# A change to a kernel

A Trainium2 kernel in raw Bass for eight cores. Each change is traced through the code before it is run; then its result is given, and at the end why.

## The inputs

From the reference program:

~~~python
D_MODEL = 1024
BATCH = 16
SEQ = 2048
DEPTH = 2
N_META = 16
BLOCK = 128
PAD_FRONT = BLOCK - N_META
ATT_HEADS = 8
ATT_KV_HEADS = 2
ATT_HEAD_DIM = 64
ATT_WIDTH = ATT_HEADS * ATT_HEAD_DIM
ATT_KV_WIDTH = ATT_KV_HEADS * ATT_HEAD_DIM
WINDOW = 128
N_BUCKETS = 32
MAX_EXACT = N_BUCKETS // 2
MAX_DISTANCE = 128
RET_HEADS = 4
RET_HEAD_DIM = 128
RET_WIDTH = RET_HEADS * RET_HEAD_DIM
ROT_BASE = 10000.0
CONV_WIDTH = 512
CONV_K = 3
N_BRANCH = 3
BRANCH_WIDTH = 512
SPLITS = (ATT_WIDTH, ATT_KV_WIDTH, ATT_KV_WIDTH, ATT_WIDTH,
          RET_WIDTH, RET_WIDTH, RET_WIDTH, RET_WIDTH,
          CONV_WIDTH, CONV_WIDTH, CONV_WIDTH, CONV_WIDTH,
          N_BRANCH * D_MODEL)
PROJ_WIDTH = 8448
RMS_EPS = 1e-6
GN_EPS = 1e-6
NEG_INF = -1e30
kernel_name = "hybrid_gated_swa_retention_shortconv"
def setup_inputs(seed: int = 0) -> dict:
    key = jax.random.key(seed)
    ks = jax.random.split(key, 10)
    f32 = jnp.float32
    x = jax.random.normal(ks[0], (BATCH, SEQ, D_MODEL), f32)
    meta_tokens = jax.random.normal(ks[1], (N_META, D_MODEL), f32)
    rel_bias = 0.1 * jax.random.normal(ks[2], (N_BUCKETS, ATT_HEADS), f32)
    norm_pre = 1.0 + 0.01 * jax.random.normal(ks[3], (DEPTH, D_MODEL), f32)
    w_in = jax.random.normal(ks[4], (DEPTH, D_MODEL, PROJ_WIDTH), f32) * (D_MODEL ** -0.5)
    conv_w = jax.random.normal(ks[5], (DEPTH, CONV_K, CONV_WIDTH), f32) * (CONV_K ** -0.5)
    attn_sinks = 0.5 * jax.random.normal(ks[6], (DEPTH, ATT_HEADS), f32)
    w_branch = jax.random.normal(ks[7], (DEPTH, N_BRANCH, BRANCH_WIDTH, D_MODEL), f32) * (BRANCH_WIDTH ** -0.5)
    w_out = jax.random.normal(ks[8], (DEPTH, D_MODEL, D_MODEL), f32) * (D_MODEL ** -0.5)
    norm_post = 1.0 + 0.01 * jax.random.normal(ks[9], (DEPTH, D_MODEL), f32)
    return {"x": x, "meta_tokens": meta_tokens, "rel_bias": rel_bias, "norm_pre": norm_pre,
            "w_in": w_in, "conv_w": conv_w, "attn_sinks": attn_sinks, "w_branch": w_branch,
            "w_out": w_out, "norm_post": norm_post}
~~~

## The kernel

This version passes the check below. Parts that the changes do not touch are left out, as marked.

~~~python
import math
from contextlib import ExitStack
import numpy as np
import concourse.bass as bass
import concourse.mybir as mybir
from concourse.bass_utils import run_bass_kernel_spmd
F32 = mybir.dt.float32
BF16 = mybir.dt.bfloat16
I32 = mybir.dt.int32
ALU = mybir.AluOpType
AF = mybir.ActivationFunctionType
AX = mybir.AxisListType
D = 1024
NM = 16
NEG = -1.0e30
RMS_EPS = 1e-6
GN_EPS = 1e-6
N_CORES = 8
NB = 4
CW = NB * 128
LG = [math.log1p(-(2.0 ** (-5.0 - h))) for h in range(4)]
G128 = [math.exp(128.0 * g) for g in LG]
GMETA = [math.exp((NM - 128.0) * g) for g in LG]
def t5_bucket_np(d):
    d = np.asarray(d)
    n = np.maximum(d, 0)
    nf = np.maximum(n, 1).astype(np.float32)
    large = 16 + (np.log(nf / np.float32(16)) / np.float32(math.log(128 / 16)) * np.float32(16)).astype(np.int32)
    large = np.minimum(large, 31)
    return np.where(n < 16, n, large)
def bucket_runs():
    bk = t5_bucket_np(np.arange(128))
    runs = []
    d = 16
    while d < 128:
        e = d
        while e + 1 < 128 and bk[e + 1] == bk[d]:
            e += 1
        runs.append((int(bk[d]), d, e))
        d = e + 1
    return runs
# ... lines 42 to 61 left out
def _cols(a, n):
    return list(range(a, a + n))
def weight_tiles():
    out = [("akv", _cols(512, 256))]
    for i in range(2):
        cols = []
        for t in (2 * i, 2 * i + 1):
            cols += _cols(t * 64, 64) + _cols((4 + t) * 64, 64)
        out.append(("aq%d" % i, cols))
    for nm, base in (("rk", 1792), ("rq", 1280), ("ag", 768), ("rg", 2816), ("cc", 3840), ("cx", 4352),
                     ("cg", 4864), ("cb", 3328)):
        for i in range(2):
            out.append(("%s%d" % (nm, i), _cols(base + 256 * i, 256)))
    out.append(("rv", _cols(2304, 512)))
    for d in range(8):
        cols = []
        for g in range(3):
            cols += _cols(5376 + g * 1024 + d * 128, 128)
        out.append(("m%d" % d, cols))
    return out
def tile_plan():
    plan = {}
    off = 0
    for nm, cols in weight_tiles():
        plan[nm] = (8, len(cols), off)
        off += 8 * 128 * len(cols)
    for d in range(8):
        plan["b%d" % d] = (12, 128, off)
# ... lines 90 to 99 left out
        for nm, cols in weight_tiles():
# ... lines 101 to 108 left out
            t = w_out[l][:, h * 512:(h + 1) * 512].reshape(8, 128, n)
            out[l, off:off + 8 * 128 * n] = t.transpose(1, 0, 2).ravel()
    return out
class Chunk:
    def __init__(self, i, l, s, k, meta, full):
        self.i, self.l, self.s, self.k, self.meta, self.full = i, l, s, k, meta, full
        self.W = NM if meta else CW
        self.nb = 1 if meta else NB
        self.T = NM if meta else 128
def make_chunks(nseq, nck, depth):
    metas, reals = [], []
    i = 0
    for l in range(depth):
        metas.append(Chunk(i, l, None, -1, True, l < depth - 1))
        i += 1
        for s in range(nseq):
            for k in range(nck):
                c = Chunk(i, l, s, k, False, True)
                c.prev = metas[l] if k == 0 else reals[-1]
                c.r = len(reals)
                reals.append(c)
                i += 1
    return metas, reals
G_ORDER = (2, 0, 1)
P1 = ([("k", 0), ("v", 0)] + [("q", t) for t in range(4)] + [("rk", t) for t in range(4)]
      + [("rv", b) for b in range(NB)] + [("rq", t) for t in range(4)])
GATES = ([("ag", t) for t in range(4)] + [("rg", t) for t in range(4)]
         + [("cg", t) for t in range(4)] + [("cb", t) for t in range(4)]
         + [(n, t) for t in range(4) for n in ("cc", "cx")])
LAG = {'xl': 18.06,
       'nsq': 6.0,
       'nrs': 5.99,
       'nmul': 2.6,
       'nstep': 3.76,
       'nT': 0.24,
# ... lines 144 to 150 left out
       'ms2': 0.2,
       'zrs': 0.25,
       'rstep': 0.2,
       'zrstep': 0.2,
       'sk': 0.5,
       'zf': 1.95,
       'zstep': 0.72,
       'za': 0.1,
# ... lines 159 to 177 left out
RSQRT = 8
S_AT = [-0.58, 3.65, 6.51, 12.54, 17.84, 23.61, 33.74, 39.04]
KV_AT = [1.18, 6.25, 24.69, 25.17]
RS_AT = [2.5, 5.0, 8.0, 10.08]
RFIN_AT = [-0.32, 2.32, 3.64, 8.61]
FIRST = {'S': [15.76, 18.29, 20.99, 23.5, 26.0, 31.0, 35.16, 35.65],
# ... lines 184 to 187 left out
def tile_of(nm, t):
    if nm in ("k", "v"):
# ... lines 190 to 200 left out
    return "%s%d" % (nm, t // 2)
def spread(a, b, first=0.0, last=1.0):
    n = len(a)
    at = [(i, 0, j) for j, i in enumerate(range(n))]
    at += [(n * (first + (last - first) * (j + 0.5) / len(b)), 1, j) for j in range(len(b))]
    return [(a if w == 0 else b)[j] for _, w, j in sorted(at)]
def period_units(cur, old):
# ... lines 208 to 221 left out
def groups_of(unit):
    return 0.5 if unit[1] == "br" else 1.0
def make_order(metas, reals):
    jobs = []
    tiles = []
    uses = {}
    starts = [0.0]
    def put(pos, kind, c, a=None):
        jobs.append((pos, len(jobs), kind, c, a))
    def norm(c, p, lead, q, step):
        for b in range(c.nb):
            put(p + b * 0.01, "xl", c, b)
            put(p + lead + b, "nsq", c, b)
        for k in range(RSQRT + 1):
            put(q - LAG["nrs"] + k * LAG["rstep"], "nrs", c, k)
        for b in range(c.nb):
            put(q + b * step - LAG["nmul"], "nmul", c, b)
            put(q + b * step, "nT", c, b)
            put(q + b * step + .1, "hTe", c, b)
    def project(p, nm, t, c):
        if nm in ("rq", "q", "ag", "rg", "cg", "cb", "m") and not c.full:
            return False
        if nm == "v":
            put(p, "pv", c)
# ... lines 246 to 250 left out
        else:
# ... lines 252 to 272 left out
            elif nm == "m":
                put(p + .1, "tme", c, t)
        return True
    def merge(p, nm, t, c):
        if nm == "br":
# ... lines 278 to 280 left out
            if g == G_ORDER[1]:
                put(p + LAG["ms1"], "ms1", c, d)
            if g == G_ORDER[2]:
                put(p + LAG["ms2"], "ms2", c, d)
        else:
            b, h = t
            put(p, "o", c, t)
            put(p + .1, "ze", c, t)
            put(p + .2, "zq", c, t)
            if h == 1 and (b % 2 == 1 or b == c.nb - 1):
                bs = [b - 1, b] if b % 2 else [b]
                for j, e in enumerate(bs):
                    put(p - LAG["xrl"] + .1 * j, "xrl", c, e)
                for k in range(RSQRT + 1):
                    put(p + LAG["zrs"] + k * LAG["zrstep"], "zrs", c, (bs[0], k))
                for j, e in enumerate(bs):
                    for f in range(2):
                        q = p + LAG["zf"] + LAG["zstep"] * (2 * j + f)
                        put(q, "zf", c, (e, f))
                        put(q + LAG["za"], "za", c, (e, f))
                    put(p + LAG["xst"] + j, "xst", c, e)
    for i in range(len(reals) + 1):
        cur = reals[i] if i < len(reals) else None
        old = reals[i - 1] if i else None
        units = period_units(cur, old)
        base = starts[-1]
        starts.append(base + sum(groups_of(x) for x in units))
        if cur is not None:
            lead = [metas[cur.l]] if cur.s == 0 and cur.k == 0 else []
# ... lines 310 to 325 left out
        at = {}
        after = base
        for w, nm, t, c in units:
# ... lines 329 to 333 left out
            key = (c.r, tile_of(nm, t))
            if key not in uses:
                uses[key] = [p - .6, p]
                tiles.append((c.l, c.r) + key[1:])
            for e in grp:
                q = p - .5 if e.meta else p
                if w == "P" or nm == "m":
                    project(q, nm, t, e)
                elif e.full:
                    if not (nm == "o" and t[0] >= e.nb):
                        merge(q, nm, t, e)
            uses[key][1] = p + .05
        if cur is None:
            continue
        for c in lead + [cur]:
# ... lines 349 to 352 left out
            for j in range(2 * c.nb):
# ... lines 354 to 369 left out
                if g == 1:
                    q = max(p + LAG["yaT"], at[("ag", 3)] + 2.0) + .01 * b
                    put(q, "yaT", c, b)
                    put(q + .1, "yag", c, b)
        for c in lead + [cur]:
# ... lines 375 to 393 left out
            if c.full:
                z += LAG["rvs"]
                for k in range(RSQRT + 1):
                    put(z + k * LAG["rstep"], "rvs", c, k)
                z += RSQRT * LAG["rstep"]
                for b in range(c.nb):
                    q = max(z + LAG["rfin"] + RFIN_AT[b], at[("rg", 3)] + 1.6 + .01 * b)
                    put(q, "rfin", c, b)
                    put(q + LAG["yrT"], "yrT", c, b)
                    put(q + LAG["yrT"] + .1, "yrg", c, b)
        for t in range(4):
            put(at[("cx", t)] - .2, "hal", cur, t)
        if i + 1 < len(reals):
            new = reals[i + 1]
            put(at[("rq", 3)] + 1.0, "rtl", new)
            q = at[("m", (7, G_ORDER[2]))] + LAG["nT"] if old is not None else starts[-1] - 12.0
            if new.s == 0 and new.k == 0:
                put(q - LAG["xl"] - 2.0, "gpl", metas[new.l])
                put(q - 7, "gps", metas[new.l])
                norm(metas[new.l], q - LAG["xl"] - .1, 5.0, q - 4, 0.0)
            norm(new, q - LAG["xl"], LAG["nsq"], q, LAG["nstep"])
    return jobs, tiles, uses, starts
def last_state(c, reals, b):
    return (not c.meta) and b == c.nb - 1 and (c.r + 1 == len(reals) or reals[c.r + 1].k == 0)
class Slots:
    def __init__(self, order, place, n, spans):
        self.of, self.last = {}, {}
        free = [-1] * n
        ended = [None] * n
        count = [0] * n
        for x, (kind, c, a) in enumerate(order):
            if kind not in spans:
                continue
            for sub, end in enumerate(spans[kind](c, a)):
                e = place[end]
                s = min(range(n), key=lambda k: free[k])
                if free[s] >= x:
                    held = [(ended[k], free[k] - x) for k in range(n)]
# ... lines 432 to 436 left out
    def __init__(self, e, own=None):
        self.e = e
        self.past = {}
        self.own = own
        self.n = 0
    def wait_ge(self, sem, v):
        if v > self.past.get(sem.name, 0):
            self.past[sem.name] = v
            self.e.wait_ge(sem, v)
    def tick(self):
        self.n += 1
        return self.own, 1
    def now(self):
        return self.own, self.n
RING_KB = 40
BIAS_BEHIND = 4
LEAD = [0.0, []]
N_WSEM = 16
def build_program(nseq=2, nblk=16, depth=2):
    nc = bass.Bass("TRN2", target_bir_lowering=False)
    SL = nblk * 128
    nck = nblk // NB
    plan, total = tile_plan()
    def din(name, shape):
        return nc.dram_tensor(name, list(shape), F32, kind="ExternalInput").ap()
# ... lines 462 to 465 left out
    wp_h = nc.dram_tensor("w_packed", [depth, total], F32, kind="ExternalInput")
# ... lines 467 to 472 left out
    out_d = nc.dram_tensor("out", [nseq, SL, D], F32, kind="ExternalOutput").ap()
    wb_h = nc.dram_tensor("w_bf16", [depth, total], BF16)
    xs_d = nc.dram_tensor("xs", [max(depth - 1, 1), nseq, SL, D], F32).ap()
    xm_d = nc.dram_tensor("xm", [max(depth - 1, 1), NM, D], F32).ap()
    G_h = nc.dram_tensor("Gscr", [8, 384], F32)
    metas, reals = make_chunks(nseq, nck, depth)
    jobs, tiles, uses, starts = make_order(metas, reals)
    ring = RING_KB * 512
    w_off, w_free = {}, {}
# ... lines 482 to 484 left out
    for t, (l, r, nm) in enumerate(tiles):
        kc, n, _ = plan[nm]
        if head + kc * n > ring:
            head = 0
        lo, hi = head, head + kc * n
        head = hi
        over = [x for x in held if x[0] < hi and lo < x[1]]
        rest = [(max(x[0], hi), x[1], x[2]) for x in over if x[1] > hi]
        rest += [(x[0], lo, x[2]) for x in over if x[0] < lo]
        held = [x for x in held if x not in over] + rest + [(lo, hi, t)]
        w_off[t] = lo
        w_free[t] = sorted(x[2] for x in over)
        ready = max([uses[(tiles[x][1], tiles[x][2])][1] for x in w_free[t]] + [-44.5])
        pos_w = max(pos_w, ready)
        if pos_w + LEAD[0] > uses[(r, nm)][0]:
            raise RuntimeError("tile %s of chunk %d comes late: %.1f, used at %.1f" % (nm, r, pos_w, uses[(r, nm)][0]))
        LEAD[1].append(uses[(r, nm)][0] - pos_w)
        first = r % (nseq * nck) == 0 and l == 0
        jobs.append((pos_w + .01, len(jobs), "w", None, t))
        if t == BIAS_BEHIND:
            jobs.append((pos_w + .01, len(jobs), "bld", None, None))
        if first:
            jobs.append((uses[(r, nm)][0] - 2.5, len(jobs), "ws", None, t))
    names = [nm for nm, _ in weight_tiles()] + ["b%d" % d for d in range(8)] + ["o0", "o1"]
    cast = [(l, nm) for l in range(1, depth) for nm in names]
    per = nseq * nck
    for j, (l, nm) in enumerate(cast):
        lo, hi = starts[(l - 1) * per + 2], starts[l * per - 1]
        jobs.append((lo + (hi - lo) * (j % len(names)) / len(names), len(jobs), "bg", None, j))
    jobs.sort(key=lambda x: (x[0], x[1]))
    order = [(k, c, a) for _, _, k, c, a in jobs]
    rank, place = {}, {}
    many = {}
# ... lines 518 to 522 left out
    def ends(c, kind, a):
        return (kind, c.i, a)
# ... lines 525 to 527 left out
    def pj_span(c, a):
        nm, t = a
        k = pj_end[nm]
        return [ends(c, k, a if k in whole else (None if nm == "k" else t))]
    bank = Slots(order, place, 8, {
# ... lines 533 to 546 left out
        "br": lambda c, a: [ends(c, "mixe", a)],
        "o": lambda c, a: [ends(c, "zq", a)],
    })
    NF, NK, NX = 11, 15, 5
# ... lines 551 to 575 left out
    with es:
        def sb(shape, dt, name):
            return es.enter_context(nc.sbuf_tensor(name, list(shape), dt))
        def sem(name):
            return es.enter_context(nc.semaphore(name))
# ... lines 581 to 591 left out
        d_rot, d_gp, d_gq = sem("d_rot"), sem("d_gp"), sem("d_gq")
        d_rel, d_sink, d_cf, d_rotm, d_ident, d_L, d_bias, d_flip = (
            sem(n) for n in ("d_rel", "d_sink", "d_cf", "d_rotm", "d_ident", "d_L", "d_bias", "d_flip"))
        d_conv = sem("d_conv")
        ps = [es.enter_context(nc.psum_tensor("ps%d" % k, [128, 512], F32)) for k in range(8)]
# ... lines 597 to 599 left out
        bias = sb([128, 8, 256], BF16, "bias")
        sink = sb([128, depth * 8], F32, "sink")
        nsink = sb([128, depth * 8], F32, "nsink")
        wcv = sb([128, depth, 3, 4], F32, "wcv")
# ... lines 604 to 626 left out
        hb = [sb([128, D], BF16, "h%d" % k) for k in range(2)]
        junk = sb([128, D], BF16, "junk")
        fb = [sb([128, 512], F32, "f%d" % k) for k in range(NF)]
        kb = [sb([128, 512], BF16, "k%d" % k) for k in range(NK)]
        kmb = [sb([128, NM], BF16, "km%d" % k) for k in range(6)]
        Y = sb([128, 512], F32, "Y")
# ... lines 633 to 635 left out
        Lr, rbT = gpost[0:8, 512:896], gpost[0:8, 896:928]
        nst = [sb([128, 24], F32, "nst%d" % k) for k in range(2)]
        ast = [sb([128, 32], F32, "ast%d" % k) for k in range(5)]
        bst = [sb([128, 24], F32, "bst%d" % k) for k in range(2)]
        rst = [sb([128, 112], F32, "rst%d" % k) for k in range(2)]
        zst = [sb([128, 24], F32, "zst%d" % k) for k in range(2)]
        a_of = Slots(order, place, 5, {"sm": lambda c, a: [ends(c, "yae", a)]})
        n_of = Slots(order, place, 2, {"nsq": lambda c, a: [ends(c, "nmul", c.nb - 1)] if a == 0 else []})
        r_of = Slots(order, place, 2, {"bn": lambda c, a: [ends(c, "rfin", c.nb - 1)] if a == 0 else []})
        z_of = Slots(order, place, 2, {
            "zq": lambda c, a: [ends(c, "zf", (min(a[0] + 1, c.nb - 1), 1))] if a[1] == 0 and a[0] % 2 == 0 else []})
        def at(kind, c, a=None):
            return done[kind], rank[(kind, c.i if c is not None else -1, a)]
        def gone(slot):
            end = slot[1]
            return (done[end[0]], rank[end]) if end is not None else (done["nT"], 0)
        def x_gone(slot):
            s, end, n = slot
            if end is None:
                return done["nmul"], 0
            if end[0] == "xst":
                return d_xs[s], 16 * x_stores[end]
            return done[end[0]], rank[end]
# ... lines 659 to 668 left out
        def x_here(kind, c, a):
            s, n = x_loads[(kind, c.i, a)]
            return d_x[s], 16 * n
        def stored(c, b):
            s, _ = x_loads[("xrl", c.i, b)]
            return d_xs[s], 16 * x_stores[("xst", c.i, b)]
        by_key = {(c.l, c.s, c.k): c for c in metas + reals}
        last_use = {}
        for (kind, c, a) in order:
            if kind == "pj":
                last_use[((c.r if not c.meta else c.l * per), tile_of(*a))] = (kind, c, a)
            elif kind in ("pv", "prv"):
                last_use[((c.r if not c.meta else c.l * per), "akv" if kind == "pv" else "rv")] = (kind, c, a)
            elif kind in ("br", "o"):
                last_use[((c.r if not c.meta else c.l * per), tile_of(kind, a))] = (kind, c, a)
        tile_no = {(r, nm): t for t, (l, r, nm) in enumerate(tiles)}
        st_of = {}
        for t, (l, r, nm) in enumerate(tiles):
            if l == 0 and r == 0:
                st_of[(l, nm)] = len(st_of)
        cast_no = {x: j for j, x in enumerate(cast)}
        by_queue = {}
        n_queue = [0, 0]
        for n, (l, r, nm) in enumerate(tiles):
# ... lines 693 to 695 left out
        def w_there(n):
            q, j = by_queue[n]
            return (d_wc, d_w)[q][j % N_WSEM], 16 * (j // N_WSEM + 1)
        def w_here(c, nm, t=None):
            return w_there(tile_no[(c.r if not c.meta else c.l * per, tile_of(nm, t))])
        def w_view(c, nm, t=None):
            name = tile_of(nm, t)
            n = tile_no[(c.r if not c.meta else c.l * per, name)]
            kc, w, _ = plan[name]
            return wr[:, w_off[n]:w_off[n] + kc * w].rearrange("p (a b) -> p a b", a=kc)
        def buf(c, n):
            return small[n] if c.meta else big[n]
        def gate_of(c, a):
            s = (km_of if c.meta else k_of).of[("tme", c.i, a, 0)]
            return (kmb if c.meta else kb)[s[0]], s
        def hT_of(c):
            return hTm if c.meta else hT[c.r % 2]
        def k_blocks(c, b):
            if c.meta:
                return 0, NM, [(0, NM, Vxm, 0)], 128
            vx = Vx[c.r % 2]
            if c.k == 0 and b == 0:
                return 128 - NM, 128 + NM, [(0, NM, vx, 0), (NM, 128, vx, 1)], 128 - NM
            return b * 128, 256, [(0, 128, vx, b), (128, 128, vx, b + 1)], 0
        def state_of(c, b):
            if b > 0:
                s = yb_of.of[("Ybe", c.i, b - 1, 0)][0]
                return Yb[s], at("Ybe", c, b - 1)
            p = c.prev
            if p.meta:
                return Ybm, at("Ybe", p, 0)
            s = yb_of.of[("Ybe", p.i, p.nb - 1, 0)][0]
            return Yb[s], at("Ybe", p, p.nb - 1)
        def rows_of(c, b):
            return slice((c.k * NB + b) * 128, (c.k * NB + b + 1) * 128)
        def tensor_program(e):
            pe = Turn(e)
            pe.wait_ge(d_ident, 16)
            for kind, c, a in order:
# ... lines 735 to 741 left out
                elif kind == "nT":
# ... lines 743 to 745 left out
                    hh = hb[h_of.of[("nmul", c.i, a, 0)][0]]
                    pe.wait_ge(*at("nmul", c, a))
                    pe.wait_ge(*gone(slot))
                    for k in range(8):
# ... lines 750 to 891 left out
                elif kind == "rO":
# ... lines 893 to 904 left out
                    for h in range(4):
                        sl = slice(h * 128, (h + 1) * 128)
                        ins = e.matmul(ps[slot[0]][0:r, sl], lhsT=it[0:r, h * 128:h * 128 + r], rhs=vv[0:r, a, sl],
                                       start=True, stop=not cross)
                        if cross:
                            ins = e.matmul(ps[slot[0]][0:r, sl], lhsT=qq[:, h, a * 128:a * 128 + r], rhs=yb[:, sl],
                                           start=False, stop=True)
                    ins.then_inc(done["rO"], 1)
                elif kind == "yrT":
# ... lines 914 to 946 left out
                    pe.wait_ge(*at("ms2", c, 7))
                    pe.wait_ge(*w_here(c, "o", a))
                    pe.wait_ge(*gone(slot))
                    for k in range(8):
                        ins = e.matmul(ps[slot[0]][0:r, :], lhsT=x[:, k, b * 128:b * 128 + r], rhs=w[:, k, :],
                                       start=(k == 0), stop=(k == 7))
                    ins.then_inc(done["o"], 1)
        def scalar_program(e):
            act = Turn(e, chain["act"])
            for kind, c, a in order:
                if kind == "bTe":
                    slot = bank.of[("bT", -1, a, 0)]
                    act.wait_ge(*at("bT", None, a))
                    e.copy(out=bias[:, 2 * a:2 * a + 2, :].rearrange("p a b -> p (a b)"), in_=ps[slot[0]][:, :]
                           ).then_inc(done["bTe"], 1)
                elif kind == "nsq":
                    r = c.T
                    x = xb[x_of.of[("xl", c.i, a, 0)][0]]
                    s = n_of.of[("nsq", c.i, 0, 0)]
                    act.wait_ge(*x_here("xl", c, a))
                    act.wait_ge(*gone(s))
                    act.wait_ge(done["nsq"], rank[("nsq", c.i, a)] - 1)
                    e.activation(out=junk[0:r, :], in_=x[0:r, :], func=AF.Square,
                                 accum_out=nst[s[0]][0:r, a:a + 1]).then_inc(done["nsq"], 1)
                elif kind == "hTe":
                    r = c.T
# ... lines 973 to 1042 left out
                elif kind == "ex":
# ... lines 1044 to 1051 left out
                    for j in range(4):
                        ins = e.activation(out=pp[p[0]][0:r, j, 0:nk], in_=sf[j // 2][0:r, j % 2, 0:nk], func=AF.Exp,
                                           scale=-1.0, bias=st[0:r, 20 + j:21 + j])
                    ins.then_inc(done["ex"], 1)
                    act.wait_ge(*at("sk", c, a))
                    e.activation(out=st[0:r, 8:12], in_=st[0:r, 4:8], func=AF.Exp).then_inc(done["se"], 1)
                elif kind == "pte":
                    b, g = a
# ... lines 1060 to 1064 left out
                    act.wait_ge(*gone(t))
                    if c.meta or len(kbs) == 2 and kbs[0][1] == NM:
                        for i, (o, n, _, _) in enumerate(kbs):
                            src = ps[slot[0]].bitcast(BF16).rearrange("p (j i q) -> p j i q", j=4, i=2)[0:n, :, i, 0:r]
# ... lines 1069 to 1099 left out
                    slot = bank.of[("o", c.i, a, 0)]
                    f = f_of.of[(kind, c.i, a, 0)]
                    act.wait_ge(*at("o", c, a))
                    act.wait_ge(*gone(f))
                    e.copy(out=fb[f[0]][0:r, :], in_=ps[slot[0]][0:r, :]).then_inc(done["ze"], 1)
                elif kind == "zq":
                    b, h = a
                    r = c.T
                    slot = bank.of[("o", c.i, a, 0)]
                    s = z_of.of[("zq", c.i, (b - b % 2, 0), 0)]
                    act.wait_ge(*at("o", c, a))
                    act.wait_ge(*at("ze", c, a))
                    act.wait_ge(*gone(s))
                    q = 2 * (b % 2) + h
                    e.activation(out=ps[slot[0]][0:r, :], in_=ps[slot[0]][0:r, :], func=AF.Square,
                                 accum_out=zst[s[0]][0:r, q:q + 1]).then_inc(done["zq"], 1)
        def vector_program(e):
            v = Turn(e, chain["dve"])
            def rsqrt_step(k, dst, src, tmp):
                if k == 0:
                    return e.tensor_single_scalar(out=tmp.bitcast(I32), in_=src.bitcast(I32), scalar=1,
                                                  op=ALU.arith_shift_right)
                if k == 1:
                    return e.tensor_scalar(out=dst.bitcast(I32), in0=tmp.bitcast(I32), scalar1=-1.0,
                                           scalar2=1597463007.0, op0=ALU.mult, op1=ALU.add)
                if k % 3 == 2:
                    return e.tensor_tensor(out=tmp, in0=dst, in1=dst, op=ALU.mult)
                if k % 3 == 0:
                    return e.scalar_tensor_tensor(out=tmp, in0=tmp, scalar=-0.5, in1=src, op0=ALU.mult, op1=ALU.mult)
                return e.scalar_tensor_tensor(out=dst, in0=tmp, scalar=1.5, in1=dst, op0=ALU.add, op1=ALU.mult)
            v.wait_ge(d_sink, 16)
            e.tensor_scalar(out=nsink[:], in0=sink[:], scalar1=-1.0, scalar2=None, op0=ALU.mult).then_inc(*v.tick())
            e.memset(Lr, NEG).then_inc(*v.tick())
            e.memset(um[:], 0.0).then_inc(*v.tick())
# ... lines 1134 to 1145 left out
            for kind, c, a in order:
                if kind == "gps":
                    v.wait_ge(d_gp, 16 * (c.l + 1))
                    e.tensor_scalar(out=gpre[:], in0=gpre[:], scalar1=32.0, scalar2=None, op0=ALU.mult
                                    ).then_inc(done["gps"], 1)
                elif kind == "gqs":
                    v.wait_ge(d_gq, 16 * (c.l + 1))
                    e.tensor_scalar(out=gpost[:], in0=gpost[:], scalar1=32.0, scalar2=None, op0=ALU.mult
                                    ).then_inc(done["gqs"], 1)
                elif kind == "nrs":
                    r, nb = c.T, c.nb
                    st = nst[n_of.of[("nsq", c.i, 0, 0)][0]]
                    if a == 0:
                        v.wait_ge(*at("nsq", c, nb - 1))
                        ins = e.tensor_scalar(out=st[0:r, 4:4 + nb], in0=st[0:r, 0:nb], scalar1=1024.0 * RMS_EPS,
                                              scalar2=None, op0=ALU.add)
                    else:
                        v.wait_ge(*at("nrs", c, a - 1))
                        ins = rsqrt_step(a - 1, st[0:r, 8:8 + nb], st[0:r, 4:4 + nb], st[0:r, 12:12 + nb])
                    ins.then_inc(done["nrs"], 1)
                elif kind == "nmul":
                    r = c.T
                    x = xb[x_of.of[("xl", c.i, a, 0)][0]]
                    st = nst[n_of.of[("nsq", c.i, 0, 0)][0]]
                    hh = h_of.of[(kind, c.i, a, 0)]
                    v.wait_ge(*at("nrs", c, RSQRT))
                    v.wait_ge(*at("gps", metas[c.l]))
                    v.wait_ge(*gone(hh))
                    e.scalar_tensor_tensor(out=hb[hh[0]][0:r, :], in0=x[0:r, :], scalar=st[0:r, 8 + a:9 + a],
                                           in1=gpre[0:r, :], op0=ALU.mult, op1=ALU.mult).then_inc(done["nmul"], 1)
                elif kind == "rtA":
                    nm, h = a
                    n = c.W
                    slot = bank.of[("pj", c.i, a, 0)]
                    fa, fx = (f_of.of[(kind, c.i, a, x)] for x in range(2))
                    A, B = fb[fa[0]], fb[fx[0]]
# ... lines 1182 to 1194 left out
                elif kind == "rtB":
# ... lines 1196 to 1199 left out
                    A, B = (fb[f_of.of[("rtA", c.i, a, x)][0]] for x in range(2))
# ... lines 1201 to 1411 left out
                elif kind == "rvs":
# ... lines 1413 to 1421 left out
                    else:
                        v.wait_ge(*at("rvs", c, a - 1))
                        ins = rsqrt_step(a - 1, st[0:r, 48:48 + n], st[0:r, 32:32 + n], st[0:r, 64:64 + n])
                    ins.then_inc(done["rvs"], 1)
                elif kind == "rfin":
# ... lines 1427 to 1429 left out
                    y = k_of.of[(kind, c.i, a, 0)]
                    v.wait_ge(*at("rvs", c, RSQRT))
                    v.wait_ge(*gone(y))
                    for h in range(4):
# ... lines 1434 to 1451 left out
                    k, _ = gate_of(c, a)
                    v.wait_ge(*at("br", c, a))
                    v.wait_ge(*at("tme", c, a))
                    v.wait_ge(*gone(f))
                    e.scalar_tensor_tensor(out=fb[f[0]][:, 0:n], in0=k[:, 0:n], scalar=1.0, in1=ps[slot[0]][:, 0:n],
                                           op0=ALU.add, op1=ALU.mult).then_inc(done["mixe"], 1)
                elif kind == "zrs":
                    r = c.T
                    b, k = a
                    bs = [b] if b + 1 == c.nb else [b, b + 1]
                    nbb = len(bs)
                    st = zst[z_of.of[("zq", c.i, (b, 0), 0)][0]]
                    if k == 0:
                        v.wait_ge(*at("zq", c, (bs[-1], 1)))
                        sv = st[0:r, 0:2 * nbb].rearrange("p (a b) -> p a b", b=2)
                        ins = e.scalar_tensor_tensor(out=st[0:r, 4:4 + nbb].unsqueeze(2), in0=sv[:, :, 0:1],
                                                     scalar=16.0 * 1024.0 * RMS_EPS, in1=sv[:, :, 1:2],
                                                     op0=ALU.add, op1=ALU.add)
                    else:
                        v.wait_ge(*at("zrs", c, (b, k - 1)))
                        ins = rsqrt_step(k - 1, st[0:r, 8:8 + nbb], st[0:r, 4:4 + nbb], st[0:r, 12:12 + nbb])
                    ins.then_inc(done["zrs"], 1)
                elif kind == "zf":
                    b, h = a
                    r = c.T
                    z = fb[f_of.of[("ze", c.i, a, 0)][0]]
                    st = zst[z_of.of[("zq", c.i, (b - b % 2, 0), 0)][0]]
                    v.wait_ge(*at("zrs", c, (b - b % 2, RSQRT)))
                    v.wait_ge(*at("ze", c, a))
                    v.wait_ge(*at("gqs", metas[c.l]))
                    e.scalar_tensor_tensor(out=z[0:r, :], in0=z[0:r, :], scalar=st[0:r, 8 + b % 2:9 + b % 2],
                                           in1=gpost[0:r, h * 512:(h + 1) * 512], op0=ALU.mult, op1=ALU.mult
                                           ).then_inc(done["zf"], 1)
        def pool_program(e):
            pl = Turn(e, chain["pool"])
            e.dma_start(out=ident[:], in_=id_d[:, 0:128]).then_inc(d_ident, 16)
            e.dma_start(out=flip, in_=id_d[:, 128:256]).then_inc(d_flip, 16)
            for kind, c, a in order:
                if kind == "w":
                    l, r_, nm = tiles[a]
                    if not (l == 0 and r_ == 0):
                        continue
                    kc, n, off = plan[nm]
                    pl.wait_ge(*x_here("xl", reals[0], NB - 1))
                    for x in w_free[a]:
                        lk, lc, la = last_use[(tiles[x][1], tiles[x][2])]
                        pl.wait_ge(*at(lk, lc, la))
                        if tiles[x][0] == 0 and tiles[x][1] == 0:
                            j = st_of[(0, tiles[x][2])]
# ... lines 1501 to 1541 left out
                elif kind == "rtB":
# ... lines 1543 to 1546 left out
                    A, B = (fb[f_of.of[("rtA", c.i, a, x)][0]] for x in range(2))
# ... lines 1548 to 1580 left out
                elif kind == "ms1":
                    n = c.W
                    A, B = (fb[f_of.of[("mixe", c.i, (a, g), 0)][0]] for g in G_ORDER[:2])
                    pl.wait_ge(*at("mixe", c, (a, G_ORDER[1])))
                    e.tensor_tensor(out=A[:, 0:n], in0=A[:, 0:n], in1=B[:, 0:n], op=ALU.add).then_inc(done["ms1"], 1)
                elif kind == "ms2":
                    n = c.W
                    A, B = (fb[f_of.of[("mixe", c.i, (a, g), 0)][0]] for g in (G_ORDER[0], G_ORDER[2]))
# ... lines 1589 to 1596 left out
                elif kind == "za":
# ... lines 1598 to 1601 left out
                    hs = slice(h * 512, (h + 1) * 512)
                    pl.wait_ge(*at("zf", c, a))
                    pl.wait_ge(*x_here("xrl", c, b))
                    e.tensor_tensor(out=x[0:r, hs], in0=z[0:r, :], in1=x[0:r, hs], op=ALU.add).then_inc(done["za"], 1)
        def sync_program(e):
            sp = Turn(e)
            e.dma_start(out=rbT, in_=relb_d.rearrange("b h -> h b")).then_inc(d_rel, 16)
            e.dma_start(out=sink[:], in_=sinks_d.rearrange("l h -> (l h)").rearrange("(o n) -> o n", o=1)
                        .broadcast_to([128, depth * 8])).then_inc(d_sink, 16)
            for kind, c, a in order:
                if kind == "once":
# ... lines 1613 to 1615 left out
                elif kind == "Lst":
                    sp.wait_ge(*at("row", None))
                    e.dma_start(out=bass.AP(G_h, 0, [[384, 8], [1, 384]]), in_=Lr).then_inc(d_L, 16)
                elif kind == "gpl":
                    if c.l:
                        sp.wait_ge(*at("nmul", reals[c.l * per - 1], NB - 1))
                    e.dma_start(out=gpre[:], in_=npre_d[c.l:c.l + 1, :].broadcast_to([128, D])).then_inc(d_gp, 16)
                elif kind == "gql":
                    if c.l == 0:
                        sp.wait_ge(d_L, 16)
                    else:
                        sp.wait_ge(*at("zf", reals[c.l * per - 1], (NB - 1, 1)))
                    e.dma_start(out=gpost[:], in_=npost_d[c.l:c.l + 1, :].broadcast_to([128, D])).then_inc(d_gq, 16)
                elif kind == "rtl":
                    if c.r:
                        sp.wait_ge(*at("rtA", reals[c.r - 1], ("rq", 3)))
                    p0 = NM + c.k * CW
                    e.dma_start(out=rot[:], in_=rot_d[:, :, p0:p0 + CW]).then_inc(d_rot, 16)
                elif kind in ("xl", "xrl"):
                    s = x_of.of[(kind, c.i, a, 0)]
                    r = c.T
                    sp.wait_ge(*x_gone(s))
                    if c.l == 0:
                        src = meta_d if c.meta else x_d[c.s, rows_of(c, a), :]
                    else:
                        src = xm_d[c.l - 1] if c.meta else xs_d[c.l - 1, c.s, rows_of(c, a), :]
                        sp.wait_ge(*stored(by_key[(c.l - 1, c.s, c.k)], a))
                    e.dma_start(out=xb[s[0]][0:r, :], in_=src).then_inc(d_x[s[0]], 16)
                elif kind == "xst":
# ... lines 1645 to 1648 left out
                    else:
                        dst = xm_d[c.l] if c.meta else xs_d[c.l, c.s, rows_of(c, a), :]
                    sp.wait_ge(*at("za", c, (a, 1)))
                    e.dma_start(out=dst, in_=xb[s][0:r, :]).then_inc(d_xs[s], 16)
                elif kind == "w":
                    l, r_, nm = tiles[a]
                    if l == 0 and r_ == 0:
                        continue
                    kc, n, off = plan[nm]
                    for x in w_free[a]:
                        lk, lc, la = last_use[(tiles[x][1], tiles[x][2])]
                        sp.wait_ge(*at(lk, lc, la))
                        if tiles[x][0] == 0 and tiles[x][1] == 0:
                            j = st_of[(0, tiles[x][2])]
                            sp.wait_ge(d_ws[j % N_WSEM], 16 * (j // N_WSEM + 1))
                    if l == 0:
                        j = st_of[(0, nm)]
                        sp.wait_ge(d_ws[j % N_WSEM], 16 * (j // N_WSEM + 1))
                    else:
                        j = cast_no[(l, nm)]
                        sp.wait_ge(d_bg[j % 4], 16 * (j // 4 + 1))
                    e.dma_start(out=wr[:, w_off[a]:w_off[a] + kc * n],
                                in_=bass.AP(wb_h, l * total + off, [[kc * n, 128], [1, kc * n]])
                                ).then_inc(w_there(a)[0], 16)
                elif kind == "ws":
                    l, r_, nm = tiles[a]
                    kc, n, off = plan[nm]
                    j = st_of[(0, nm)]
                    sp.wait_ge(*w_there(a))
                    if j >= N_WSEM:
                        sp.wait_ge(d_ws[j % N_WSEM], 16 * (j // N_WSEM))
                    e.dma_start(out=bass.AP(wb_h, l * total + off, [[kc * n, 128], [1, kc * n]]),
                                in_=wr[:, w_off[a]:w_off[a] + kc * n]).then_inc(d_ws[j % N_WSEM], 16)
            for s in range(NX):
                sp.wait_ge(d_xs[s], 16 * x_last[s])
            for j in range(min(N_WSEM, len(st_of))):
                sp.wait_ge(d_ws[j], 16 * ((len(st_of) - 1 - j) // N_WSEM + 1))
        LEFT[0] = nc.sbuf_bytes_remaining
        with nc.allow_non_contiguous_dma(reason="small constant loads"):
# ... lines 1688 to 1695 left out
LEFT = [0]
_CACHE = {}
def _get_program(key):
    if key not in _CACHE:
        _CACHE[key] = build_program(*key)
    return _CACHE[key]
def kernel(x, meta_tokens, rel_bias, norm_pre, w_in, conv_w, attn_sinks, w_branch, w_out, norm_post):
    x = np.ascontiguousarray(np.asarray(x, dtype=np.float32))
    B, SL, _ = x.shape
# ... lines 1705 to 1719 left out
    for c in range(N_CORES):
        m = dict(shared)
        m["x"] = x[c * nseq:(c + 1) * nseq]
        in_maps.append(m)
    res = run_bass_kernel_spmd(nc, in_maps, core_ids=list(range(N_CORES)))
    return np.concatenate([np.asarray(r["out"]) for r in res.results], axis=0).astype(np.float32)
~~~

## The check

Each version is built for the chip and then run in the instruction-level simulator with its race detector on. The run must end, and the outputs must be finite and agree with the reference within bounds. A version can fail by a data race, a semaphore race, a deadlock, NaN or inf, wrong values, a read of memory that it has not written, or a refusal by the build. The simulator fills memory that was never written with NaN and refuses most reads of bytes that still belong to an earlier tile.

## Change 1, to the kernel above

~~~diff
--- before.py
+++ after.py
@@ -115,6 +115,7 @@
         self.W = NM if meta else CW
         self.nb = 1 if meta else NB
         self.T = NM if meta else 128
+        self.last = False
 def make_chunks(nseq, nck, depth):
     metas, reals = [], []
     i = 0
@@ -128,6 +129,7 @@
                 c.r = len(reals)
                 reals.append(c)
                 i += 1
+    reals[-1].last = True
     return metas, reals
 G_ORDER = (2, 0, 1)
 P1 = ([("k", 0), ("v", 0)] + [("q", t) for t in range(4)] + [("rk", t) for t in range(4)]
@@ -287,8 +289,8 @@
             put(p, "o", c, t)
             put(p + .1, "ze", c, t)
             put(p + .2, "zq", c, t)
-            if h == 1 and (b % 2 == 1 or b == c.nb - 1):
-                bs = [b - 1, b] if b % 2 else [b]
+            bs = out_part(c, b)
+            if h == 1 and b == bs[-1]:
                 for j, e in enumerate(bs):
                     put(p - LAG["xrl"] + .1 * j, "xrl", c, e)
                 for k in range(RSQRT + 1):
@@ -413,6 +415,10 @@
                 norm(metas[new.l], q - LAG["xl"] - .1, 5.0, q - 4, 0.0)
             norm(new, q - LAG["xl"], LAG["nsq"], q, LAG["nstep"])
     return jobs, tiles, uses, starts
+def out_part(c, b):
+    if c.last:
+        return [b]
+    return [x for x in (b - b % 2, b - b % 2 + 1) if x < c.nb]
 def last_state(c, reals, b):
     return (not c.meta) and b == c.nb - 1 and (c.r + 1 == len(reals) or reals[c.r + 1].k == 0)
 class Slots:
@@ -449,7 +455,8 @@
     def now(self):
         return self.own, self.n
 RING_KB = 40
-BIAS_BEHIND = 4
+BIAS_BEHIND = 5
+LATE_STORES = 7
 LEAD = [0.0, []]
 N_WSEM = 16
 def build_program(nseq=2, nblk=16, depth=2):
@@ -504,7 +511,8 @@
         if t == BIAS_BEHIND:
             jobs.append((pos_w + .01, len(jobs), "bld", None, None))
         if first:
-            jobs.append((uses[(r, nm)][0] - 2.5, len(jobs), "ws", None, t))
+            use = uses[(r, nm)]
+            jobs.append((use[1] + .1 if t < LATE_STORES else use[0] - 2.5, len(jobs), "ws", None, t))
     names = [nm for nm, _ in weight_tiles()] + ["b%d" % d for d in range(8)] + ["o0", "o1"]
     cast = [(l, nm) for l in range(1, depth) for nm in names]
     per = nseq * nck
@@ -643,7 +651,7 @@
         n_of = Slots(order, place, 2, {"nsq": lambda c, a: [ends(c, "nmul", c.nb - 1)] if a == 0 else []})
         r_of = Slots(order, place, 2, {"bn": lambda c, a: [ends(c, "rfin", c.nb - 1)] if a == 0 else []})
         z_of = Slots(order, place, 2, {
-            "zq": lambda c, a: [ends(c, "zf", (min(a[0] + 1, c.nb - 1), 1))] if a[1] == 0 and a[0] % 2 == 0 else []})
+            "zq": lambda c, a: [ends(c, "zf", (out_part(c, a[0])[-1], 1))] if a == (out_part(c, a[0])[0], 0) else []})
         def at(kind, c, a=None):
             return done[kind], rank[(kind, c.i if c is not None else -1, a)]
         def gone(slot):
@@ -953,6 +961,8 @@
                     ins.then_inc(done["o"], 1)
         def scalar_program(e):
             act = Turn(e, chain["act"])
+            act.wait_ge(d_sink, 16)
+            e.activation(out=nst[0][0:1, 20:21], in_=sink[0:1, 0:1], func=AF.Square)
             for kind, c, a in order:
                 if kind == "bTe":
                     slot = bank.of[("bT", -1, a, 0)]
@@ -1106,11 +1116,12 @@
                     b, h = a
                     r = c.T
                     slot = bank.of[("o", c.i, a, 0)]
-                    s = z_of.of[("zq", c.i, (b - b % 2, 0), 0)]
+                    b0 = out_part(c, b)[0]
+                    s = z_of.of[("zq", c.i, (b0, 0), 0)]
                     act.wait_ge(*at("o", c, a))
                     act.wait_ge(*at("ze", c, a))
                     act.wait_ge(*gone(s))
-                    q = 2 * (b % 2) + h
+                    q = 2 * (b - b0) + h
                     e.activation(out=ps[slot[0]][0:r, :], in_=ps[slot[0]][0:r, :], func=AF.Square,
                                  accum_out=zst[s[0]][0:r, q:q + 1]).then_inc(done["zq"], 1)
         def vector_program(e):
@@ -1458,7 +1469,7 @@
                 elif kind == "zrs":
                     r = c.T
                     b, k = a
-                    bs = [b] if b + 1 == c.nb else [b, b + 1]
+                    bs = out_part(c, b)
                     nbb = len(bs)
                     st = zst[z_of.of[("zq", c.i, (b, 0), 0)][0]]
                     if k == 0:
@@ -1475,11 +1486,12 @@
                     b, h = a
                     r = c.T
                     z = fb[f_of.of[("ze", c.i, a, 0)][0]]
-                    st = zst[z_of.of[("zq", c.i, (b - b % 2, 0), 0)][0]]
-                    v.wait_ge(*at("zrs", c, (b - b % 2, RSQRT)))
+                    b0 = out_part(c, b)[0]
+                    st = zst[z_of.of[("zq", c.i, (b0, 0), 0)][0]]
+                    v.wait_ge(*at("zrs", c, (b0, RSQRT)))
                     v.wait_ge(*at("ze", c, a))
                     v.wait_ge(*at("gqs", metas[c.l]))
-                    e.scalar_tensor_tensor(out=z[0:r, :], in0=z[0:r, :], scalar=st[0:r, 8 + b % 2:9 + b % 2],
+                    e.scalar_tensor_tensor(out=z[0:r, :], in0=z[0:r, :], scalar=st[0:r, 8 + b - b0:9 + b - b0],
                                            in1=gpost[0:r, h * 512:(h + 1) * 512], op0=ALU.mult, op1=ALU.mult
                                            ).then_inc(done["zf"], 1)
         def pool_program(e):
@@ -1675,6 +1687,9 @@
                     kc, n, off = plan[nm]
                     j = st_of[(0, nm)]
                     sp.wait_ge(*w_there(a))
+                    if a < LATE_STORES:
+                        lk, lc, la = last_use[(r_, nm)]
+                        sp.wait_ge(*at(lk, lc, la))
                     if j >= N_WSEM:
                         sp.wait_ge(d_ws[j % N_WSEM], 16 * (j // N_WSEM))
                     e.dma_start(out=bass.AP(wb_h, l * total + off, [[kc * n, 128], [1, kc * n]]),
~~~

### Trace

1. Hunks in order.
 - `Chunk.last` defaults to False, and `reals[-1].last = True` marks one chunk.
 - `merge` takes `bs = out_part(c, b)`, which moves `xrl`, `zrs`, `zf`, `za`, `xst` jobs.
 - `out_part` is new: `[b]` for the last chunk, otherwise the pair.
 - `BIAS_BEHIND` goes 4 to 5, which moves the `bld` job. `LATE_STORES = 7` is new.
 - The `ws` job of tiles 0..6 moves to `use[1] + .1`.
 - `z_of` spans follow `out_part` (two `zst` slots).
 - ScalarE gains a `d_sink` wait and a Square into `nst[0][0:1, 20:21]`.
 - `zq` and `zf` use `b - b0` for the `zst` columns and `b0` for the slot lookup, and `zrs` takes `bs` from `out_part`.
 - The sync `ws` branch gains a wait on `last_use[(r_, nm)]`.

2. `out_part` for chunks that are not last. With nb=4, b=0 or 1 gives [0,1] and b=2 or 3 gives [2,3]. With the meta chunk nb=1, b=0 gives [0]. The trigger `h == 1 and b == bs[-1]` fires at b=1, 3, or meta 0, as before. Unchanged for these.

3. Last chunk, columns. b=3: `b0`=3, so `q` is 0 and 1. `zrs` has nbb=1: `sv` is `st[:, 0:2]` as [128,1,2], output `st[:, 4:5]`, `dst` 8:9, `tmp` 12:13. `zf` reads `8 + b - b0` = 8. The `zq` key is `(b0, 0)`, and the span starts on `a == (b, 0)` for every b, so the lookup `("zq", c.i, (b, 0), 0)` exists for 0..3. Every column read was written by `zq` or an earlier `zrs` step of that b.

4. Do waits still name existing ranks? `zrs` at k=0 waits `("zq", c, (b, 1))`. `zf` waits `("zrs", c, (b0, RSQRT))`, and `zrs` jobs are put with `(bs[0], k)`, which is `(b, k)`. Ranks come from the same order. `gql` waits `zf` of `reals[c.l*per-1]` at `(NB-1, 1)`, still put. These close.

5. Is a `zst` slot reused too soon? Two slots serve four blocks. If units run (0,0),(0,1),(1,0),... one apart, block 0's `zq` is at p+.2 and its `zf` (0,1) at p+1+1.95+.72 = p+3.67. Block 1 starts at p+2.2, block 2 at p+4.2, block 3 at p+6.2 against block 1's end at p+5.67. Two slots suffice. Slot reuse is ordered: `zq` does `act.wait_ge(*gone(s))` on the old `zf`, and the new `zrs` waits for the new `zq`, so VectorE's write of column 4 follows the old read of column 8.

6. That sum depends on the order from `period_units`, which is left out. An order with all h=0 units first would keep four blocks open, and `Slots` appears to stop the build when no slot is free. The printed lines do not show such an order, so this stays a residual risk. The f and x slots get one block at a time instead of two, so their demand does not rise by this rule.

7. Do `xrl` and `xst` order correctly on sync? `xrl` is at p - LAG, and `xst` waits `("za", c, (a, 1))`, whose `x_here("xrl")` precedes it in the queue. No cycle.

8. ScalarE warm-up. `sink` is filled by the sync DMA with `.then_inc(d_sink, 16)`, the only printed increment; ScalarE waits for 16. VectorE only reads `sink`. The target is column 20 of `nst[0]`, width 24. `nsq` writes columns 0..3, and `nrs` uses 4..15; nothing printed touches column 20. Partition 0, fp32, SBUF to SBUF is legal. It has no increment, and no reader exists to need one. The following ScalarE job writes elsewhere. Closed.

9. `BIAS_BEHIND`: tiles 0..8 share the start position. Sizes in elements: `akv`, `aq0`, `aq1`, `rk0`, `rk1` at 2048, `rv` 4096, `rq0`, `rq1`, `ag0` at 2048, a total of 20480, exactly `ring` = 40*512. So `bld` moves behind one more tile load that frees nothing and waits only for the `xl` of `reals[0]`. The `bld` handler itself is left out; no new edge is visible.

10. Late stores: can a cycle form? Tile 9 (`ag1`) wraps onto `akv`. Its load is at `uses[1] + .01`, while `akv`'s store is now at `uses[1] + .1`, later in the order. If that load sat on the sync queue, it would wait for `d_ws` of a store behind itself. It does not: sync does `if l == 0 and r_ == 0: continue`, and the load is issued by pool.

11. Next, does sync reach that store while pool is stalled? The first period starts with P1 alone, about k 0, v 1, q 2-5, rk 6-9, rv 10-13, rq 14-17. The `akv` load-over is at 1.06 and its store at 1.15. The store waits the tile's load (issued at the start) and the last PE use near 1, positioned before 1.06. Sync jobs ahead of it would have to need a pool job after 1.06. `xst` needs `za`, which is far later.

12. Stores of tiles 7 and up sit at `use[0] - 2.5`: `rq1` at about 12.9, `ag0` 14.9, both loaded at the start; `ag1` about 16.9, its load at 1.06. Middle: `rk0` last use near 7, store near 7.15. Last: `rq0` store near 15.15, load-over near 15.06. The ones before 15.15 need only early loads, so the queue moves on.

13. Is the blocked sync queue needed by the PE job it waits for? PE work up to `use[1]` depends on jobs earlier in the shared order, already ahead of the store on sync. The `Lst`, `once` and `gql` positions are partly left out; no late one is shown.

14. Semaphores. Tiles 0..6 own `d_ws[0..6]` alone until j=16. The store with j=22 waits `d_ws[6] >= 16` and comes far later. For `w_there`, load x+16 on the same semaphore comes after pool's load over x, which waits for x's store, so the store's wait is met only by its own load. The load-over still waits `at(lk, lc, la)` and `d_ws`, so the late read of `wr` is finished before the overwrite.

15. `last_use[(r_, nm)]` with r_=0 exists: `pj`, `pv`, `prv` fill `akv`, `aq`, `rk`, `rv`, `rq`, and the meta of layer 0 maps to r=0.

16. Weighing: no fault follows from the printed lines. The riskiest new access is the late DMA read of ring tiles 0..6; the pool wait on `d_ws[j % N_WSEM]` closes it, and the `continue` on sync closes the cycle. The residual doubts are the `zst` slot count under the unseen unit order and an unseen sync position. The forecast is a pass.

Verdict before the run: it passes the check (chance of passing: 82 in 100).

### Result

The version passed the check. It also gave the right result on a Trainium2 chip.

## Why change 1 passed

A near version failed with a data race:

~~~text
RaceCondition: Single-core race (core 0)
WRITE(junk) without proper synchronization with prior op WRITE(junk) which is Activation instruction #1, but this WRITE is only synchronized with Activation instructions through #0.
Prior Instruction I-20608 : ACT Activation out=[dt.bfloat16@junk_set:[[1024, 1], [1, 1]]] in=[dt.float32@sink_set:[[16, 1], [1, 1]], 0, 1, 0] func=ActivationFunctionType.Square 
Current Instruction I-20610 : ACT Activation out=[dt.bfloat16@junk_set:[[1024, 16], [1, 1024]], dt.float32@nst0_set:[[24, 16], [1, 1]]] in=[dt.float32@x0_set:[[1024, 16], [1, 1024]], 0, 1, 0] func=ActivationFunctionType.Square  update:S[s_nsq]++1
~~~

From that version to this one (the hunks that bear on the fault; 5 others are left out):

~~~diff
--- before.py
+++ after.py
@@ -969,5 +963,5 @@
             act = Turn(e, chain["act"])
             act.wait_ge(d_sink, 16)
-            e.activation(out=junk[0:1, 0:1], in_=sink[0:1, 0:1], func=AF.Square)
+            e.activation(out=nst[0][0:1, 20:21], in_=sink[0:1, 0:1], func=AF.Square)
             for kind, c, a in order:
                 if kind == "bTe":
~~~

The riskiest access is the added ScalarE Square. It carries no `then_inc`, so no semaphore wait can name it, and it is safe here because no later access overlaps its output. The line that keeps it right is `e.activation(out=nst[0][0:1, 20:21], in_=sink[0:1, 0:1], func=AF.Square)`. The printed code uses columns 0 to 3 of `nst` for `nsq` sums and 4 to 15 for `nrs`, so nothing else printed touches column 20. Its input is covered by `act.wait_ge(d_sink, 16)`.

The near version wrote `junk[0:1, 0:1]` instead. Every `nsq` uses `junk` as scratch output, and one `nsq` is ordered behind the one before it by `act.wait_ge(done["nsq"], rank[("nsq", c.i, a)] - 1)`. For the first `nsq` that value is 0, and `wait_ge` in the Turn helper emits nothing for 0. The message names this pair: I-20608 writes `junk_set`, and I-20610, 16 partitions wide with `S[s_nsq]++1`, writes it again, synchronized only through #0.

The deciding rule comes from the message: two Activation instructions on ScalarE that write the same bytes still need a wait or an explicit drain between them. The skill pages call the ScalarE queue strict FIFO. The near version on a chip: not run.

The trace in hindsight. The forecast was right. Step 8 decided it: it named the missing increment, put the target in column 20 and checked the columns in use, which is the difference from the near version. Steps 5, 9, 11 and 12 rested on the unit order in `period_units`, step 9 also on the unseen `bld` handler, step 13 on unseen sync positions, and step 14 on the unseen `by_queue` assignment. The pass settles for this build the doubt in step 6 about two `zst` slots, and in step 13 about a cycle on the sync queue.

To carry over. When a warm-up instruction without an increment is added to an engine, check that its output bytes are touched by no later instruction, the same engine's scratch writes included. A wait chain that starts at 0 does not order the first user behind it.
